# A change to a kernel

A Trainium2 kernel in raw Bass. Each change is traced through the code before it is run; then its result is given, and at the end why.

## The inputs

From the reference program:

~~~python
D_MODEL = 1024
BATCH = 1
SEQ = 256
DEPTH = 2
DEC_BATCH = 8
DEC_SEQ = 4
PAST_LEN = 2048
PAGE_SIZE = 128
SSD_HEAD_DIM = 64
SSD_INNER = D_MODEL
SSD_HEADS = SSD_INNER // SSD_HEAD_DIM
SSD_GROUPS = 2
SSD_HPG = SSD_HEADS // SSD_GROUPS
SSD_STATE = 128
SSD_CONV = 4
SSD_CHUNK = 128
SSD_CONV_DIM = SSD_INNER + 2 * SSD_GROUPS * SSD_STATE
SSD_IN = SSD_INNER + SSD_CONV_DIM + SSD_HEADS
RWKV_HEAD_DIM = 64
RWKV_DIM = D_MODEL
RWKV_HEADS = RWKV_DIM // RWKV_HEAD_DIM
RWKV_DECAY_LORA = 64
RWKV_A_LORA = 64
RWKV_GATE_LORA = 128
RWKV_IN = 3 * RWKV_DIM + RWKV_DECAY_LORA + RWKV_A_LORA + RWKV_GATE_LORA
RWKV_LN_EPS = 64e-5
MLA_HEADS = 8
MLA_NOPE = 128
MLA_ROPE = 64
MLA_QK = MLA_NOPE + MLA_ROPE
MLA_V = 128
MLA_Q_RANK = 512
MLA_KV_RANK = 256
MLA_IN = MLA_Q_RANK + MLA_KV_RANK + MLA_ROPE
MLA_OUT = MLA_HEADS * MLA_V
ROPE_BASE = 10000.0
Q_BLOCK = 128
IN_DIM = SSD_IN + RWKV_IN + MLA_IN
N_BRANCH = 3
D_FF = 2816
FFN_CONV = 3
NORM_EPS = 1e-6
~~~

The reference program's inputs, by name, type and shape:

~~~text
x_prompt: float32 [1, 256, 1024]
x_sample: float32 [8, 4, 1024]
cache_kv_latent: float32 [2, 160, 128, 256]
cache_k_rope: float32 [2, 160, 128, 64]
page_table: int32 [8, 16]
state_ssm: float32 [2, 8, 16, 64, 128]
state_ssm_conv: float32 [2, 8, 3, 1536]
state_rwkv: float32 [2, 8, 16, 64, 64]
state_rwkv_shift: float32 [2, 8, 3328]
state_ffn_conv: float32 [2, 8, 2, 5632]
norm_mix_g: float32 [2, 1024]
w_in: float32 [2, 1024, 6736]
ssd_conv_w: float32 [2, 4, 1536]
ssd_conv_b: float32 [2, 1536]
ssd_dt_bias: float32 [2, 16]
ssd_a_log: float32 [2, 16]
ssd_d: float32 [2, 16]
ssd_norm_g: float32 [2, 1024]
rwkv_shift_mu: float32 [2, 3328]
rwkv_w0: float32 [2, 1024]
rwkv_w_up: float32 [2, 64, 1024]
rwkv_a0: float32 [2, 1024]
rwkv_a_up: float32 [2, 64, 1024]
rwkv_g_up: float32 [2, 128, 1024]
rwkv_k_k: float32 [2, 1024]
rwkv_k_a: float32 [2, 1024]
rwkv_r_k: float32 [2, 16, 64]
rwkv_ln_g: float32 [2, 1024]
rwkv_ln_b: float32 [2, 1024]
mla_q_a_g: float32 [2, 512]
mla_w_q_b: float32 [2, 512, 8, 192]
mla_kv_a_g: float32 [2, 256]
mla_w_kb: float32 [2, 256, 8, 128]
mla_w_vb: float32 [2, 256, 8, 128]
mla_q_norm_g: float32 [2, 192]
mla_k_norm_g: float32 [2, 192]
w_gate: float32 [2, 1024, 3072]
b_gate: float32 [2, 3072]
w_o_ssd: float32 [2, 1024, 1024]
w_o_rwkv: float32 [2, 1024, 1024]
w_o_mla: float32 [2, 1024, 1024]
w_out: float32 [2, 1024, 1024]
norm_ffn_g: float32 [2, 1024]
ffn_w_up: float32 [2, 1024, 5632]
ffn_conv_w: float32 [2, 3, 5632]
ffn_conv_b: float32 [2, 5632]
ffn_w_down: float32 [2, 2816, 1024]
~~~

## The kernel

This version passes the check below. Parts that the changes do not touch are left out, as marked.

~~~python
from contextlib import ExitStack
import numpy as np
import concourse.bass as bass
from concourse import mybir
F32 = mybir.dt.float32
I32 = mybir.dt.int32
F32R = mybir.dt.float32r
ALU = mybir.AluOpType
ACT = mybir.ActivationFunctionType
AX = mybir.AxisListType
ds = bass.ds
P = 128
# ... lines 13 to 16 left out
NB = 8
NS = 4
NSAM = NB * NS
T = SEQ + NSAM
TOK = [(0, 128), (128, 128), (SEQ, NSAM)]
PAGES = 16
NPOOL = 160
# ... lines 24 to 29 left out
HEADS, NOPE, ROPE, QRANK, KVRANK = 8, 128, 64, 512, 256
# ... lines 31 to 40 left out
BANK = 512
# ... lines 42 to 69 left out
        at, n = CCOL[name]
# ... lines 71 to 95 left out
    for n, (first, rows) in enumerate(TOK):
# ... lines 97 to 120 left out
    def __init__(self, eng, sem, base=0):
        self.eng, self.sem, self.base, self.n = eng, sem, base, 0
# ... lines 123 to 126 left out
class Kit:
    def __init__(self, nc, dram):
        self.nc, self.d = nc, dram
    def col(self, name, j=0, n=None, rows=P):
        at, width = CCOL[name]
        return self.const[0:rows, at + j:at + (width if n is None else j + n)]
    def par(self, name, j=0, n=1):
        at, width = PCOL[name]
        return self.params[:, at + j:at + j + n]
    def ldram(self, name):
        a = self.d[name]
        names = "abcdefg"[:len(a.shape) - 1]
        s = a[ds(self.layer, 1)]
        sp = " ".join(names)
        first = f"(l {names[0]})" if names else "l"
        return s.rearrange(f"l {sp} -> {first} {' '.join(names[1:])}")
class Stage:
# ... lines 144 to 152 left out
    def sem(self, name):
        s = self.nc.alloc_semaphore(name + self.tag)
        self.sems.append(s)
        return s
    def sb(self, name, shape, dt=F32):
        return self.ctx.enter_context(self.nc.sbuf_tensor(name + self.tag, shape, dt))
    def ps(self, name, shape, dt=F32):
        return self.ctx.enter_context(self.nc.psum_tensor(name + self.tag, shape, dt))
# ... lines 161 to 176 left out
def bc(ap, n):
    return ap.unsqueeze(len(ap.shape)).to_broadcast(list(ap.shape) + [n])
def load_x(nc, k):
    with Stage(nc) as st:
# ... lines 181 to 192 stand in the diff
                for d in range(DT):
                    for n, (first, rows) in enumerate(TOK):
                        last = nc.tensor.transpose(banks[:, d, first:first + rows],
                                                   x_tm[0:rows, n, d * P:(d + 1) * P], k.col("ident", 0, rows, rows))
                    last.then_inc(transposed, 1)
            @block.vector
            def _(dve):
                for d in range(DT):
                    dve.wait_ge(transposed, d + 1)
                    nc.vector.tensor_copy(k.xT[:, d, :], banks[:, d, 0:T]).then_inc(copied, 1)
def load_unit(sp, k, ring, loaded, split, w, first_col, width, turn, slot, first):
    if not first:
        sp.wait_ge(split, (turn - 1) * RING + slot + 1)
    at = (turn * RING + slot) * width + first_col
    sp.dma_start(ring[:, slot, :].rearrange("p (t n) -> p t n", n=width),
                 w[:, ds(at, width)].rearrange("(t p) n -> p t n", p=P)).then_inc(loaded[slot], 16)
def round_unit(nc, act, ring, heads, loaded, multiplied, rounded, turn, slot, first, per=16, tiles=DT * 2):
    act.wait_ge(loaded[slot], (turn + 1) * per)
    if not first:
        act.wait_ge(multiplied, (turn - 1) * RING + (slot + 1))
    nc.scalar.copy(heads[:, slot, 0:tiles * P], ring[:, slot, 0:tiles * P]).then_inc(rounded, 1)
def rest_unit(ops, eng, ring, heads, rests, rounded, split, turn, slot, tiles=DT * 2):
    eng.wait_ge(rounded, turn * RING + (slot + 1))
    ops.tensor_tensor(rests[:, slot, 0:tiles * P], ring[:, slot, 0:tiles * P],
                            heads[:, slot, 0:tiles * P].bitcast(F32), ALU.subtract).then_inc(split, 1)
# ... lines 218 to 221 left out
def ahead(turn, slot):
# ... lines 223 to 228 stand in the diff
        ring = st.sb("mla_w", [P, 4, DT, 256])
# ... lines 230 to 232 left out
        kpeT = ring[0:ROPE, 2, :, :].rearrange("p t n -> p (t n)")[:, 0:T]
        spent = sq[:, :, :].rearrange("p a b -> p (a b)")
        lat_tm = spent[:, 0:3 * KVRANK].rearrange("p (n r) -> p n r", n=3)
        rot = spent[:, 3 * KVRANK:3 * KVRANK + 384].rearrange("p (n j c) -> p n j c", n=3, j=4)
# ... lines 237 to 250 left out
        turned, lat_kept, step = st.sem("transposed"), st.sem("latent_rows_ready"), st.sem("dve_step")
        rotated, back, back_kept, stored = st.sem("rotated"), st.sem("kpe_turned_back"), st.sem("kpe_T_ready"), st.sem("stored")
        with st.block() as block:
            @block.sync
            def _(sp):
                for q in range(4):
                    sp.dma_start(ring[:, 0, 2 * q:2 * q + 2, :],
                                 w[2 * q * P:2 * (q + 1) * P, OFF_MLA:OFF_MLA + 256].rearrange("(t p) n -> p t n", p=P)).then_inc(piece_in[q], 16)
                for i in range(1, 3):
                    sp.dma_start(ring[:, i, :, :], w[:, OFF_MLA + 256 * i:OFF_MLA + 256 * (i + 1)].rearrange("(t p) n -> p t n", p=P)).then_inc(loaded[i], 16)
                sp.wait_ge(y_summed, 2)
                for j in range(2):
                    sp.dma_start(ring[:, 3, :, j * ROPE:(j + 1) * ROPE], w[:, OFF_MLA + 768:OFF_MLA + 832].rearrange("(t p) n -> p t n", p=P)).then_inc(loaded[3], 16)
                for buf, name in ((k.w_kb, "mla_w_kb"), (k.w_vb, "mla_w_vb")):
                    sp.dma_start(buf[:, :, :], k.ldram(name).rearrange("(t p) h e -> p t (h e)", p=P)).then_inc(kv_in, 16)
                sp.wait_ge(kv_in, 32)
                sp.wait_ge(lat_kept, 2)
                sp.dma_start(k.ldram("p_kv_latent").rearrange("o (n p) r -> p (o n) r", p=P), lat_tm[:, 0:2, :]).then_inc(stored, 16)
                sp.dma_start(k.ldram("s_kv_latent").rearrange("b t r -> (b t) r"), lat_tm[0:NSAM, 2, :]).then_inc(stored, 16)
                sp.wait_ge(rotated, 3)
                sp.dma_start(k.ldram("p_k_rope").rearrange("o (n p) r -> p (o n) r", p=P), k.kpe_tm[:, 0:2, :]).then_inc(stored, 16)
                sp.dma_start(k.ldram("s_k_rope").rearrange("b t r -> (b t) r"), k.kpe_tm[0:NSAM, 2, :]).then_inc(stored, 16)
                sp.wait_ge(stored, 64)
# ... lines 274 to 315 left out
                    last = nc.tensor.transpose(banks[0:rows, 2, n * ROPE:(n + 1) * ROPE], kpeT[:, first:first + rows], k.col("ident", 0, ROPE, ROPE))
# ... lines 317 to 325 left out
                    last = nc.tensor.transpose(banks[0:ROPE, 5, first:first + rows], k.kpe_tm[0:rows, n, :], k.col("ident", 0, rows, rows))
# ... lines 327 to 370 left out
            def _(dve):
# ... lines 372 to 390 left out
                def split_piece(q):
                    t = slice(2 * q, 2 * q + 2)
                    dve.wait_ge(piece_rounded, q + 1)
                    nc.vector.tensor_tensor(rests[:, 0, t, :], ring[:, 0, t, :], heads[:, 0, t, :].bitcast(F32), ALU.subtract).then_inc(piece_split, 1)
                for n in range(2):
                    c(nc.vector.tensor_reduce(mean[:, n, :], by_head(k.y_rows, n), AX.X, ALU.add))
                    c(nc.vector.tensor_scalar(mean[:, n, :], mean[:, n, :], 1.0 / 64, None, ALU.mult))
                    nc.vector.tensor_tensor(by_head(y, n), by_head(k.y_rows, n), bc(mean[:, n, :], 64), ALU.subtract).then_inc(centred, 1)
# ... lines 399 to 427 left out
def mla_qkv(nc, k):
    with Stage(nc) as st:
# ... lines 430 to 434 left out
        gain = st.sb("qk_gain", [P, QK])
# ... lines 436 to 441 stand in the diff
        def groups(n):
# ... lines 443 to 445 left out
        with st.block() as block:
# ... lines 447 to 452 stand in the diff
                    first, rows = TOK[n]
# ... lines 454 to 473 left out
                def turns(n):
                    rows, g0 = rows_of(n), 8 * n
                    pe.wait_ge(normed, n + 1)
                    for g, (what, part, half) in enumerate(groups(n)):
                        if g0 + g >= 2:
                            pe.wait_ge(t_kept, g0 + g - 1)
# ... lines 480 to 569 left out
def mla_prompt(nc, k):
    with Stage(nc) as st:
        s = st.sb("scores", [P, 2, 384])
        pT = st.sb("probs_T", [P, 2, 384])
        top, den = st.sb("score_max", [P, 2, 2]), st.sb("prob_sum", [P, 2, 2])
# ... lines 575 to 580 stand in the diff
        normed, turned, t_kept, out, o_kept, step = (st.sem(n) for n in ("probs_normed", "probs_turned", "probs_T_ready", "head_made", "head_kept", "dve_step"))
        spans = ((0, 128), (128, 384))
# ... lines 583 to 593 stand in the diff
                    b = h % 2
                    if h >= 2:
                        pe.wait_ge(masked, h - 1)
                    for qt, (a, z) in enumerate(spans):
                        o = banks[:, b, a:z]
                        qs = slice(qt * P, (qt + 1) * P)
                        nc.tensor.matmul(o, k.qnT[:, h, qs], k.knT[:, h, 0:z - a], start=True, stop=False, skip_group_check=True)
                        last = nc.tensor.matmul(o, k.qrT[:, h, qs], k.krT[:, h, 0:z - a], start=False, stop=True, skip_group_check=True)
                    last.then_inc(scored, 1)
# ... lines 603 to 607 left out
                            last = nc.tensor.transpose(banks[0:NSAM, 6 + g % 2, i * P:(i + 1) * P], k.samT[:, g // 2, 4 * (g % 2) + i, :], k.col("ident"))
                        last.then_inc(row_turned, 1)
                def turn(h):
                    b = h % 2
                    pe.wait_ge(normed, h + 1)
                    if h >= 2:
                        pe.wait_ge(t_kept, h - 1)
                    for j in range(3):
                        last = nc.tensor.transpose(banks[:, 2 + b, j * P:(j + 1) * P], s[:, b, j * P:(j + 1) * P], k.col("ident"))
                    last.then_inc(turned, 1)
                def values(h):
                    b = h % 2
                    pe.wait_ge(t_kept, h + 1)
# ... lines 621 to 660 left out
            def _(dve):
                c = Chain(dve, step)
                causal = k.col("causal", 0, P)
                def peaks(h):
                    b = h % 2
                    dve.wait_ge(scored, h + 1)
# ... lines 667 to 692 left out
def mla_absorb(nc, k):
    with Stage(nc) as st:
        kbT = st.sb("w_kb_T", [P, HEADS, KVRANK])
        sq = st.sb("new_key_sq", [NSAM, HEADS * NOPE])
        sqp = st.sb("new_rope_sq", [NSAM, ROPE])
        ss, ssp = st.sb("new_key_sumsq", [NSAM, HEADS]), st.sb("new_rope_sumsq", [NSAM, 1])
        mask = st.sb("new_mask", [NSAM, NSAM])
# ... lines 700 to 711 stand in the diff
                    for half in range(2):
                        for i in range(4):
                            last = nc.tensor.transpose(banks[:, 2 * r + half, i * P:(i + 1) * P],
                                                       k.w_kb[:, r, (4 * half + i) * P:(4 * half + i + 1) * P], k.col("ident"))
# ... lines 716 to 721 left out
                pe.wait_ge(t_kept, 4)
# ... lines 723 to 734 left out
            def _(act):
                for r in range(2):
                    for half in range(2):
                        act.wait_ge(turned, 2 * r + half + 1)
                        nc.scalar.copy(kbT[:, 4 * half:4 * half + 4, r * P:(r + 1) * P],
                                       banks[:, 2 * r + half, :].rearrange("p (i n) -> p i n", n=P)).then_inc(t_kept, 1)
                act.wait_ge(new_made, 1)
                nc.scalar.activation(sq[:, :], banks[0:NSAM, 5:7, :], ACT.Square).then_inc(squared, 1)
                nc.scalar.activation(sqp[:, :], k.kpe_tm[0:NSAM, 2, :], ACT.Square, accum_out=ssp[:, :]).then_inc(squared, 1)
                act.wait_ge(summed, 1)
                nc.scalar.activation(ss[:, :], ss[:, :], ACT.Ln, bias=k.col("eps", rows=NSAM), scale=1.0 / QK).then_inc(inverse, 1)
                act.wait_ge(inverse, 1)
                nc.scalar.activation(ss[:, :], ss[:, :], ACT.Exp, scale=-0.5).then_inc(inverse, 1)
# ... lines 748 to 793 left out
        rows = slice(v0, v0 + VQ)
        S, tmp = k.state[:, rows, :], k.state_tmp[:, :, :]
# ... lines 796 to 806 left out
def cache_attention(nc, k):
# ... lines 808 to 812 left out
    LW = KVRANK + 1
    ROPE_AT = (10, 13)
    Q_AT = 8
    NEW = 0
# ... lines 817 to 826 stand in the diff
        sums = st.sb("latent_sums", [P, LW])
        fold = st.sb("fold_groups", [P, 32])
        free = k.w_kb[:, :, :].rearrange("p a b -> p (a b)")
        def reuse(first, *shape):
            n = int(np.prod(shape))
            letters = "abc"[:len(shape)]
            spaced = " ".join(letters)
            return free[:, first:first + n].rearrange(f"p ({spaced}) -> p {spaced}", **dict(zip(letters, shape)))
        s = reuse(0, 2, J, 32)
        ss = reuse(1088, 2, PAGES, HEADS)
        kpT = reuse(1344, 2, P)
        top, inv, diag = (reuse(1600 + 32 * n, 1, 32)[:, 0, :] for n in range(3))
        diag = diag[0:32, :]
        kpe_sq = k.samT[:, 0:2, :, :].rearrange("p a b c -> p (a b c)").rearrange("p (j c) -> p j c", c=ROPE)
        sq = st.sb("key_sq", [P, 2, KW + 32])
        ssp = st.sb("rope_sumsq", [P, PAGES])
# ... lines 843 to 851 stand in the diff
            "page_turned", "page_head_ready", "page_T_ready", "page_keys_made", "page_scored", "page_squared", "page_summed", "page_scores_kept"))
        rope_sq, rope_sum, tot, inverse = (st.sem(n) for n in ("rope_squared", "rope_summed", "sumsq_total", "inverse_root"))
        scaled, topped, top_turned, peaked, spread, shifted, exped = (st.sem(n) for n in (
            "scores_scaled", "page_max_ready", "max_turned", "max_diag_ready", "max_spread", "scores_shifted", "exp_ready"))
        outed, sums_kept, folded, divided, vmade, step, ready = (st.sem(n) for n in (
# ... lines 857 to 864 left out
        def is_first(b):
            return isinstance(b, int) and b == 0
        def is_last(b):
            return isinstance(b, int) and b == LAST
        def query_cols(slot):
            return slice(0, 32) if slot == 0 else slice(32 + KW, WQ)
        def first_key(slot):
            return 32 if slot == 0 else 0
        def score_place(x, slot):
            return (3 * x, 0) if slot == 0 else (3 * x + 2, KB - 32)
# ... lines 875 to 900 stand in the diff
                                 k.state[b:P:NB, :, :].rearrange("p v k -> p (v k)")).then_inc(rwkv_out, 16)
                sp.wait_ge(rwkv_out, 16 * NB)
            @block.gpsimd
            def _(pool):
                pool.wait_ge(rows_back, 16 * (1 + NB))
# ... lines 906 to 933 stand in the diff
                        for n in range(3):
                            cols = slice(at + n * KB, at + (n + 1) * KB)
                            for r in range(2):
                                for m, (c, w) in enumerate(((ch, wh), (ch, wl), (cl, wh))):
                                    last = nc.tensor.matmul(kbank[:, 3 * x + n, 0:KB], c[:, x, r * P:(r + 1) * P], w[:, r, cols],
                                                            start=r == 0 and m == 0, stop=r == 1 and m == 2, skip_group_check=True)
                        last.then_inc(keyed, 1)
                        bank, o = score_place(x, slot)
                        nc.tensor.matmul(kbank[:, bank, o:o + 32], kpT[:, j // 2 % 2, :], k.qr[:, x, ds(b, 1), :].rearrange("p o c -> p (o c)"),
                                         start=False, stop=True, skip_group_check=True).then_inc(scored, 1)
                        if not is_first(b):
                            finish(b - 1, 1 - slot, j)
                def finish(b, slot, at):
                    if at == TURN_TOP:
                        pe.wait_ge(topped, b + 1)
                        nc.tensor.transpose(mbank[0:32, 0:128], top[:, :], k.col("ident")).then_inc(top_turned, 1)
# ... lines 950 to 952 left out
                                         start=True, stop=True, skip_group_check=True).then_inc(spread, 1)
# ... lines 954 to 959 stand in the diff
                            last = nc.tensor.matmul(mbank[32 * g:32 * g + 32, 0:LW], s[:, slot, j, :], c, start=j < 4, stop=j + 4 >= J,
                                                    skip_group_check=True)
                        last.then_inc(outed, 1)
                    if at == FOLD:
                        pe.wait_ge(sums_kept, b + 1)
                        for r in range(2):
                            nc.tensor.matmul(mbank[:, 320 + r * 32:320 + (r + 1) * 32], sums[:, r * P:(r + 1) * P], fold[:, :],
# ... lines 967 to 973 stand in the diff
                pe.wait_ge(divided, NB)
# ... lines 975 to 980 left out
            def _(act):
                nc.scalar.copy(wh[:, :, 32:32 + KW], k.w_kb[:, :, :]).then_inc(w_heads, 1)
                def query(b, slot):
                    nc.scalar.copy(wh[:, :, query_cols(slot)], k.qa[:, :, ds(b, 1), :].rearrange("p r o c -> p r (o c)")).then_inc(q_headed, 1)
# ... lines 985 to 987 left out
                def head(b, j):
                    x = j % 2
# ... lines 990 to 999 stand in the diff
                        x = j % 2
                        if j + 2 < PAGES:
                            head(b, j + 2)
                        elif not is_last(b):
                            head(b + 1, j + 2 - PAGES)
                        act.wait_ge(scored, base + (j + 1))
# ... lines 1006 to 1020 stand in the diff
                    if at == LN:
# ... lines 1022 to 1026 left out
                    if at == NEW:
                        nc.scalar.copy(s[:, slot, PAGES, :], k.new_scores[:, ds(b, 1), :].rearrange("p o c -> p (o c)")).then_inc(new_kept, 1)
                    if at == TURN_TOP:
                        act.wait_ge(peak_ready, b + 1)
                        nc.scalar.activation(diag[:, :], k.col("ident", 0, 32, 32), ACT.Copy, scale=peak[:, 0:1]).then_inc(peaked, 1)
# ... lines 1032 to 1038 left out
            def _(dve):
                nc.vector.memset(lat[:, :, :, KVRANK:LW], 1.0).then_inc(ready, 1)
                nc.vector.memset(new_c1[:, KVRANK:LW], 1.0).then_inc(ready, 1)
                nc.vector.tensor_copy(new_c1[:, 0:KVRANK], k.new_c[:, :]).then_inc(ready, 1)
                nc.vector.tensor_reduce(fold[:, :], k.col("ident").rearrange("p (g c) -> p c g", g=4), AX.X, ALU.add).then_inc(ready, 1)
                dve.wait_ge(w_heads, 1)
                nc.vector.tensor_tensor(wl[:, :, 32:32 + KW], k.w_kb[:, :, :], wh[:, :, 32:32 + KW].bitcast(F32), ALU.subtract).then_inc(w_split, 1)
                def query_rest(b, slot):
                    dve.wait_ge(q_headed, b + 1)
                    cols = query_cols(slot)
                    nc.vector.tensor_tensor(wl[:, :, cols], k.qa[:, :, ds(b, 1), :].rearrange("p r o c -> p r (o c)"),
                                            wh[:, :, cols].bitcast(F32), ALU.subtract).then_inc(q_split, 1)
# ... lines 1051 to 1060 stand in the diff
                        x = j % 2
                        if j + 2 < PAGES:
# ... lines 1063 to 1071 stand in the diff
                            query_rest(b + 1, 1 - slot)
                        if j - 1 in ROPE_AT:
                            half = ROPE_AT.index(j - 1)
                            dve.wait_ge(rope_sq, b * 2 + (half + 1))
                            nc.vector.tensor_reduce(ssp[:, 8 * half:8 * half + 8], kpe_sq[:, :, :], AX.X, ALU.add).then_inc(rope_sum, 1)
                        if not is_first(b):
                            finish(b - 1, 1 - slot, j)
                def finish(b, slot, at):
                    if at == TOTAL:
                        dve.wait_ge(summed, b * PAGES + PAGES)
                        dve.wait_ge(rope_sum, b * 2 + 2)
                        nc.vector.tensor_tensor(ss[:, slot, :, :], ss[:, slot, :, :], bc(ssp[:, :], HEADS), ALU.add).then_inc(tot, 1)
                    if at == SCALE:
                        dve.wait_ge(inverse, b * 2 + 2)
                        dve.wait_ge(taken, b * PAGES + PAGES)
# ... lines 1087 to 1095 left out
                    if at == SPREAD:
                        dve.wait_ge(spread, b + 1)
                        nc.vector.tensor_tensor(s[:, slot, :, :], s[:, slot, :, :], mbank[:, 288:320].unsqueeze(1).to_broadcast([P, J, 32]), ALU.subtract).then_inc(shifted, 1)
                    if at == KEEP:
                        dve.wait_ge(outed, b * GROUPS + GROUPS)
                        nc.vector.tensor_copy(sums[:, :], mbank[:, 0:LW]).then_inc(sums_kept, 1)
                    if at == DIVIDE:
                        dve.wait_ge(folded, b + 1)
                        nc.vector.reciprocal(inv[:, :], mbank[:, 384:416]).then_inc(step, 1)
# ... lines 1105 to 1111 stand in the diff
                nc.vector.tensor_copy(k.o_mla[:, :, SEQ:T], mbank[:, 0:256].rearrange("p (h c) -> p h c", h=HEADS))
def ssd_project(nc, k):
# ... lines 1114 to 1117 left out
    w = k.ldram("w_in")
# ... lines 1119 to 1124 left out
        rows = st.sb("conv_last_rows", [3 + 3 * NB, SSD_CONV_DIM])
# ... lines 1126 to 1139 left out
        turned, rows_kept, stored, dt_made = (st.sem(n) for n in ("rows_turned", "rows_kept", "rows_stored", "dt_made"))
# ... lines 1141 to 1186 left out
                            last = nc.tensor.transpose(banks[:, 7, t * NSAM:(t + 1) * NSAM], sam_rows[:, t * P:(t + 1) * P], k.col("ident", 0, NSAM, NSAM))
# ... lines 1188 to 1191 left out
                    last = nc.tensor.transpose(banks[0:27, 2 + t // 4, t % 4 * P:(t % 4 + 1) * P], last_T[:, t, :], k.col("ident"))
# ... lines 1193 to 1299 left out
def merge(nc, k):
# ... lines 1301 to 1303 left out
    with Stage(nc) as st:
# ... lines 1305 to 1319 left out
        with st.block() as block:
            @block.sync
            def _(sp):
                for u in range(NU):
                    r = u % RING
                    if u >= RING:
                        sp.wait_ge(split, u - RING + 1)
                    for g in range(2):
                        if u < N:
                            br, d = u // DT, u % DT
                            src = wg[:, gate_tile(u) * P:(gate_tile(u) + 1) * P] if g == 0 else k.ldram(branches[br][0])[:, d * P:(d + 1) * P]
                        else:
                            d = 2 * (u - N) + g
                            src = k.ldram("w_out")[:, d * P:(d + 1) * P]
                        sp.dma_start(ring[:, r, g * DT * P:(g + 1) * DT * P].rearrange("p (t n) -> p t n", n=P),
                                     src.rearrange("(t p) n -> p t n", p=P)).then_inc(loaded[r], 16)
# ... lines 1336 to 1398 left out
            def _(dve):
# ... lines 1400 to 1414 left out
                for u in range(N):
# ... lines 1416 to 1424 left out
                    ps = banks[:, 2 * (u % 4) + 1, 0:T]
# ... lines 1426 to 1438 left out
def ffn(nc, k):
# ... lines 1440 to 1442 left out
    with Stage(nc) as st:
# ... lines 1444 to 1453 left out
        rows = st.sb("conv_last_rows", [2 + 2 * NB, 3, BANK])
# ... lines 1455 to 1458 left out
        step, kept, turned, rows_kept = (st.sem(n) for n in ("dve_step", "pads_zero", "rows_turned", "rows_kept"))
        stored = [st.sem(f"rows_stored{r}") for r in range(3)]
        added = st.sem("x_added")
        squared, summed, inverse, scaled, headed, rested = (st.sem(n) for n in (
# ... lines 1463 to 1473 left out
            def _(sp):
                def unit(i, r, first):
                    if not first:
                        sp.wait_ge(split, (i - 1) * RING + r + 1)
                    for g in range(2):
                        sp.dma_start(ring[:, r, g * DT * P:(g + 1) * DT * P].rearrange("p (t n) -> p t n", n=P),
                                     wu[:, ds((i * RING + r) * P + g * D_FF, P)].rearrange("(t p) n -> p t n", p=P)).then_inc(loaded[r], 16)
                rounds(sp, FT, RING, unit)
                for u in range(FT, FT + ND):
                    r, (d, half) = u % RING, down(u)
                    sp.wait_ge(split, u - RING + 1)
                    for q, (t0, t1) in enumerate(((0, 6), (6, HT))):
                        sp.dma_start(ring[:, r, t0 * P:t1 * P].rearrange("p (t n) -> p t n", n=P),
                                     k.ldram("ffn_w_down")[(half * HT + t0) * P:(half * HT + t1) * P, d * P:(d + 1) * P].rearrange(
                                         "(t p) n -> p t n", p=P)).then_inc(loaded[r], 16)
# ... lines 1489 to 1522 left out
                            last = nc.tensor.transpose(banks[0:18, q % 6, i * P:(i + 1) * P], last_T[:, 4 * q + i, :], k.col("ident"))
# ... lines 1524 to 1653 left out
        turned, kept, stored = st.sem("x_turned"), st.sem("x_rows_ready"), st.sem("x_stored")
        with st.block() as block:
            @block.tensor
            def _(pe):
                for n, (first, rows) in enumerate(TOK):
                    for d in range(DT):
                        last = nc.tensor.transpose(banks[0:rows, 2 * n + d // 4, d % 4 * P:(d % 4 + 1) * P], k.xT[:, d, first:first + rows], k.col("ident"))
                    last.then_inc(turned, 1)
            @block.vector
            def _(dve):
                for n, (first, rows) in enumerate(TOK):
                    dve.wait_ge(turned, n + 1)
                    nc.vector.tensor_copy(x_tm[0:rows, n, :], banks[0:rows, 2 * n:2 * n + 2, :].rearrange("p a n -> p (a n)")).then_inc(kept, 1)
            @block.sync
            def _(sp):
                sp.wait_ge(kept, 3)
                sp.dma_start(k.d["y_prompt"].rearrange("o (n p) d -> p (o n) d", p=P), x_tm[:, 0:2, :]).then_inc(stored, 16)
                sp.dma_start(k.d["y_sample"].rearrange("b t d -> (b t) d"), x_tm[0:NSAM, 2, :]).then_inc(stored, 16)
                sp.wait_ge(stored, 32)
# ... lines 1673 to 1678 left out
        last = nc.tensor.matmul(total, k.col("ones"), sq[:, d, :], start=d == 0, stop=d == DT - 1, skip_group_check=True)
# ... lines 1680 to 1697 left out
def rwkv_enter(nc, k):
    UNITS = [24, 25] + list(range(8, 16)) + list(range(0, 8)) + list(range(16, 24))
# ... lines 1700 to 1719 left out
    with Stage(nc) as st:
# ... lines 1721 to 1735 left out
        rows = early[:, RWKV_IN + SSD_CONV_DIM:RWKV_IN + SSD_CONV_DIM + 4 * P].rearrange("p (t n) -> p t n", n=P)
# ... lines 1737 to 1746 left out
        squared, summed, inverse, scaled, headed, rested = (st.sem(n) for n in (
            "squared", "squares_summed", "inverse_root_ready", "norm_scaled", "norm_headed", "norm_rested"))
        turned, rows_out, stored = st.sem("last_transposed"), st.sem("last_rows_ready"), st.sem("last_stored")
# ... lines 1750 to 1753 left out
        cum_ready, before, to_end, e_before, e_end, samples_kept = (st.sem(n) for n in (
            "decay_sums_ready", "sum_before_ready", "sum_to_end_ready", "exp_before", "exp_to_end", "kk_samples_kept"))
# ... lines 1756 to 1781 left out
        with st.block() as block:
# ... lines 1783 to 1864 left out
                        last = nc.tensor.transpose(banks[0:1 + NB, 2 + done % 2, i * P:(i + 1) * P], last_T[:, first + i, :], k.col("ident"))
# ... lines 1866 to 1869 left out
                nc.tensor.transpose(banks[:, 7, 0:n], rows[0:n, 0, :], k.col("ident", 0, n, n)).then_inc(p_turned, 1)
# ... lines 1871 to 1876 left out
                            last = nc.tensor.transpose(turn_shift[:, t * NB:(t + 1) * NB], shift_rows[:, t * P:(t + 1) * P], k.col("ident", 0, NB, NB))
# ... lines 1878 to 1888 left out
                            last = nc.tensor.transpose(banks[:, 2, t * P:t * P + n], rows[0:n, t, :], k.col("ident", 0, n, n))
# ... lines 1890 to 1908 left out
            def _(act):
# ... lines 1910 to 1936 left out
                def gate(d):
                    act.wait_ge(g_made, d + 1)
                    bank = banks[:, 3 + 2 * (d % 2), :]
# ... lines 1940 to 2024 left out
            def _(dve):
# ... lines 2026 to 2032 left out
                def mix(s):
                    tile, bank = UNITS[s], banks[:, s % 2, :]
# ... lines 2035 to 2142 left out
def rwkv_tiles(nc, k):
    CHUNKS = SEQ // CH
    with Stage(nc) as st:
# ... lines 2146 to 2153 left out
        H, S = flat(k.bendT[:, :, :]), flat(k.kendT[:, :, :])
# ... lines 2155 to 2199 left out
        with st.block() as block:
            @block.tensor
            def _(pe):
# ... lines 2203 to 2214 left out
                def turn(slot, block):
                    for t in range(DT):
                        last = nc.tensor.transpose(banks[:, 2 * slot + t // 4, t % 4 * P:(t % 4 + 1) * P], block(t), k.col("ident"))
                    return last
# ... lines 2219 to 2364 left out
            def _(pool):
                for n in range(6):
                    for g in range(2):
                        if n == 0:
                            pool.wait_ge(kept["l"], g + 1)
                        else:
                            pool.wait_ge(made["z"], 2 * (n - 1) + g + 1)
                        nc.gpsimd.tensor_tensor(tiles(Ln, g), tiles(L, g), mask(f"level{n}"), ALU.mult).then_inc(level_in, 1)
# ... lines 2373 to 2429 left out
            def _(sp):
                sp.wait_ge(kept["st"], 2)
                sp.dma_start(k.ldram("p_rwkv").rearrange("o (t h) v k -> (o h v) t k", h=2), state_rows).then_inc(st_out, 16)
                sp.wait_ge(st_out, 16)
def ssd_tiles(nc, k):
    SAM = 2
    cols = [slice(first, first + rows) for first, rows in TOK]
    with Stage(nc) as st:
# ... lines 2438 to 2471 left out
        with st.block() as block:
            @block.tensor
            def _(pe):
                ident = k.col("ident")
# ... lines 2476 to 2799 left out
            def _(sp):
                for b in range(NB):
                    sp.dma_start(nat[:, b, :, :], k.ldram("state_ssm")[b:b + 1].rearrange("b (t h) p n -> (b h p) t n", h=2)).then_inc(state_in[b], 16)
                for b in range(NB):
                    sp.wait_ge(nat_ready, b + 1)
                    sp.dma_start(k.ldram("s_ssm")[b:b + 1].rearrange("b (t h) p n -> (b h p) t n", h=2), nat[:, b, :, :]).then_inc(s_out, 16)
                sp.wait_ge(p_kept, 1)
                sp.dma_start(k.ldram("p_ssm").rearrange("o (t h) p n -> (o h p) t n", h=2), xdd[:, 0, :].rearrange("p (t n) -> p t n", n=P)).then_inc(p_out, 16)
                sp.wait_ge(s_out, 16 * NB)
                sp.wait_ge(p_out, 16)
def layer_program(nc, k):
    def sb_in(scope, side="left"):
        return lambda name, shape: scope.enter_context(nc.sbuf_tensor(name, shape, F32, side=side))
# ... lines 2813 to 2815 left out
        sb = sb_in(lay, "right")
# ... lines 2817 to 2858 left out
        sb = sb_in(lay)
# ... lines 2860 to 2867 left out
def hybrid_trunk(nc, dram):
    k = Kit(nc, dram)
    with ExitStack() as ctx:
        def sb(name, shape, dt=F32):
            return ctx.enter_context(nc.sbuf_tensor(name, shape, dt))
# ... lines 2873 to 2881 left out
        k.pages = ctx.enter_context(nc.sbuf_tensor("page_ids", [1, NB * PAGES], I32))
# ... lines 2883 to 2902 left out
def kernel(**inputs):
# ... lines 2904 to 2909 left out
    for name in _INS:
        a = _np.ascontiguousarray(inputs[name])
        arrays[f"in_{name}_dram"] = a
        dram[name] = nc.dram_tensor(f"in_{name}_dram", a.shape, _mybir.dt.from_np(a.dtype), kind="ExternalInput").ap()
    c = const_array()
    arrays["in_const_dram"] = c
# ... lines 2916 to 2922 stand in the diff
    return tuple(r.results[0][f"out_{i}_dram"] for i in range(len(_OUTS)))
~~~

## The check

Each version is built for the chip and then run in the instruction-level simulator with its race detector on. The run must end, and the outputs must be finite and agree with the reference within bounds. A version can fail by a data race, a semaphore race, a deadlock, NaN or inf, wrong values, a read of memory that it has not written, or a refusal by the build. The simulator fills memory that was never written with NaN and refuses most reads of bytes that still belong to an earlier tile.

## Change 1, to the kernel above

~~~diff
--- before.py
+++ after.py
@@ -181,12 +181,15 @@
         x_tm = st.sb("x_tm", [P, 3, D])
         banks = st.ps("x_banks", [P, 8, BANK])
         loaded, transposed, copied = st.sem("x_loaded"), st.sem("x_transposed"), st.sem("x_copied")
+        page_in = st.sem("page_table_loaded")
         with st.block() as block:
             @block.sync
             def _(sp):
                 sp.dma_start(k.const[:, :], k.d["const"]).then_inc(loaded, 16)
                 sp.dma_start(x_tm[:, 0:2, :], k.d["x_prompt"].rearrange("o (n p) d -> p (o n) d", p=P)).then_inc(loaded, 16)
                 sp.dma_start(x_tm[0:NSAM, 2, :], k.d["x_sample"].rearrange("b t d -> (b t) d")).then_inc(loaded, 16)
+                sp.dma_start(k.pages[:, :], k.d["page_table"].rearrange("b (o n) -> o (b n)", o=1)).then_inc(page_in, 16)
+                sp.wait_ge(page_in, 16)
             @block.tensor
             def _(pe):
                 pe.wait_ge(loaded, 48)
@@ -223,6 +226,15 @@
     if slot + 2 < RING:
         return turn, slot + 2, isinstance(turn, int) and turn == 0
     return turn + 1, slot + 2 - RING, False
+def gather_pages(sp, k, b, pages, gathered):
+    for j in pages:
+        page = sp.value_load(k.pages[0:1, ds(b * PAGES + j, 1)], min_val=0, max_val=NPOOL - 1)
+        row = ds(page, 1)
+        sp.dma_start(k.d["page_latents"][b:b + 1, :, j, :].rearrange("o i c -> (o i) c"),
+                     k.ldram("cache_kv_latent")[row].rearrange("o (i t) r -> (o i) (t r)", t=4)).then_inc(gathered, 16)
+        sp.dma_start(k.d["page_ropes"][b:b + 1, :, j // 2, :, j % 2, :].rearrange("o i t c -> (o i) t c"),
+                     k.ldram("cache_k_rope")[row].rearrange("o (i t) c -> (o i) t c", t=4)).then_inc(gathered, 16)
+    return 32 * len(pages)
 def mla_project(nc, k):
     w = k.ldram("w_in")
     with Stage(nc) as st:
@@ -436,6 +448,7 @@
         ss = st.sb("qk_sumsq", [P, 2, HEADS])
         banks = st.ps("qkv_banks", [P, 8, BANK])
         loaded, made, step = st.sem("weights_loaded"), st.sem("rows_made"), st.sem("dve_step")
+        gathered = st.sem("pages_gathered")
         q_kept, k_kept, v_kept = st.sem("q_kept"), st.sem("k_kept"), st.sem("v_kept")
         q_rope, squared, summed, inverse, normed = (st.sem(n) for n in ("q_rotated", "squared", "summed", "inverse_root", "normed"))
         turned, t_kept = st.sem("bank_turned"), st.sem("bank_kept")
@@ -447,6 +460,8 @@
             @block.sync
             def _(sp):
                 sp.dma_start(w_q[:, :, :], k.ldram("mla_w_q_b").rearrange("(t p) h e -> p t (h e)", p=P)).then_inc(loaded, 16)
+                n = sum(gather_pages(sp, k, b, range(PAGES), gathered) for b in range(2))
+                sp.wait_ge(gathered, n)
             @block.tensor
             def _(pe):
                 def products(n):
@@ -575,6 +590,7 @@
         rows = st.sb("sample_rows", [NSAM, 6, D])
         banks = st.ps("attn_banks", [P, 8, BANK])
         row_turned, row_kept, rows_out = st.sem("rows_turned"), st.sem("rows_kept"), st.sem("rows_stored")
+        gathered = st.sem("pages_gathered")
         def row_groups(h):
             return range(2 * h, min(2 * h + 2, 12))
         scored, masked, peaked, exped = (st.sem(n) for n in ("scored", "masked", "max_ready", "exp_ready"))
@@ -583,11 +599,13 @@
         with st.block() as block:
             @block.sync
             def _(sp):
+                n = gather_pages(sp, k, 2, range(PAGES), gathered)
                 sp.wait_ge(row_kept, 12)
                 for n in range(6):
                     sp.dma_start(k.d["scratch_vec"][n].rearrange("h r d -> r h d"),
                                  rows[:, n, :].rearrange("r (h d) -> r h d", d=64)).then_inc(rows_out, 16)
                 sp.wait_ge(rows_out, 96)
+                sp.wait_ge(gathered, n)
             @block.tensor
             def _(pe):
                 def score(h):
@@ -700,12 +718,7 @@
         banks = st.ps("absorb_banks", [P, 8, BANK])
         turned, t_kept, made, qa_kept = st.sem("kb_turned"), st.sem("kb_T_kept"), st.sem("qa_made"), st.sem("qa_kept")
         new_made, squared, summed, inverse, step = (st.sem(n) for n in ("new_keys_made", "new_squared", "new_summed", "new_inverse", "dve_step"))
-        page_in = st.sem("page_table_loaded")
         with st.block() as block:
-            @block.sync
-            def _(sp):
-                sp.dma_start(k.pages[:, :], k.d["page_table"].rearrange("b (o n) -> o (b n)", o=1)).then_inc(page_in, 16)
-                sp.wait_ge(page_in, 16)
             @block.tensor
             def _(pe):
                 for r in range(2):
@@ -817,10 +830,14 @@
     TOTAL, LN, EXP, SCALE, TOP, TURN_TOP, SPREAD, SOFT = 0, 1, 2, 3, 4, 6, 7, 8
     VALUES = {10: (0, 8), 12: (8, J)}
     GROUPS = len(VALUES)
+    BLK = 3
+    AHEAD = 3
     KEEP, FOLD, DIVIDE = 13, 14, 15
     with Stage(nc) as st:
         lat = st.sb("latents", [P, 2, PAGES, LW])
-        kpe = st.sb("rope_keys", [P, 2, PAGES, ROPE])
+        kpe = st.sb("rope_keys", [P, 2, PAGES // 2, ROPE])
+        blk = st.sb("latent_blocks", [P, BLK, 4, 4, 2, 32])
+        rblk = st.sb("rope_blocks", [P, BLK, 2, 4, 32])
         ch, cl = st.sb("latent_T_head", [P, 2, KVRANK], F32R), st.sb("latent_T_rest", [P, 2, KVRANK], F32R)
         wh, wl = st.sb("w_kb_head", [P, 2, WQ], F32R), st.sb("w_kb_rest", [P, 2, WQ], F32R)
         new_c1 = st.sb("new_c_and_one", [P, LW])
@@ -843,9 +860,12 @@
         peak = st.sb("query_max", [32, 1])
         acc = k.qa
         kbank = st.ps("key_banks", [P, 6, BANK])
-        xbank = st.ps("turn_bank", [P, BANK])
+        xbank = st.ps("turn_bank", [P, 2, 2 * P])
         mbank = st.ps("misc_bank", [P, BANK])
-        in_l = [[st.sem(f"latents_loaded{i}_{g}") for g in range(4)] for i in range(2)]
+        in_l = [[st.sem(f"latents_loaded{i}_{h}") for h in range(2)] for i in range(2)]
+        in_r = [st.sem(f"rope_keys_loaded{h}") for h in range(2)]
+        in_b = [st.sem(f"blocks_loaded{i}") for i in range(BLK)]
+        gathered = {b: st.sem(f"pages_gathered{b}") for b in range(3, NB)}
         w_heads, w_split, q_headed, q_split = (st.sem(n) for n in (
             "weight_heads_ready", "weights_split", "query_heads_ready", "query_split"))
         turned, headed, t_kept, keyed, scored, squared, summed, taken = (st.sem(n) for n in (
@@ -875,26 +895,51 @@
         with st.block() as block:
             @block.sync
             def _(sp):
-                def load(b, slot, g):
-                    for j in range(4 * g, 4 * g + 4):
-                        page = sp.value_load(k.pages[0:1, ds(b * PAGES + j, 1)], min_val=0, max_val=NPOOL - 1)
-                        row = ds(page, 1)
-                        sp.dma_start(lat[:, slot, j, 0:KVRANK], k.ldram("cache_kv_latent")[row].rearrange("o p r -> (o p) r")).then_inc(in_l[slot][g], 16)
-                        sp.dma_start(kpe[:, slot, j, :], k.ldram("cache_k_rope")[row].rearrange("o p r -> (o p) r")).then_inc(in_l[slot][g], 16)
-                load(0, 0, 0)
+                def load_blocks(n):
+                    b, g, i = n // 4, n % 4, n % BLK
+                    if n >= BLK:
+                        sp.wait_ge(turned, 4 * (n - BLK + 1))
+                    if b >= 3 and g == 0:
+                        sp.wait_ge(gathered[b], 32 * PAGES)
+                    latents = k.d["page_latents"][b][:, 4 * g:4 * g + 4, :].rearrange("i j (m q f) -> q i (j m) f", q=4, f=32)
+                    ropes = k.d["page_ropes"][b][:, 2 * g:2 * g + 2, :, :, :].rearrange("i j t x (h f) -> x h i (j t) f", f=32)
+                    for q in range(4):
+                        rows = slice(32 * q, 32 * q + 32)
+                        sp.dma_start(blk[rows, i, :, :, :, :].rearrange("i j t r f -> i (j t r) f"), latents[q]).then_inc(in_b[i], 16)
+                        sp.dma_start(rblk[rows, i, :, :, :].rearrange("i j t f -> i (j t) f"), ropes[q // 2, q % 2]).then_inc(in_b[i], 16)
+                def load_latents(b, half):
+                    if b >= 2:
+                        sp.wait_ge(outed, (b - 2) * GROUPS + half + 1)
+                    for t in range(4):
+                        sp.dma_start(lat[32 * t:32 * t + 32, b % 2, 8 * half:8 * half + 8, 0:KVRANK],
+                                     k.d["page_latents"][b][:, 8 * half:8 * half + 8, t * KVRANK:(t + 1) * KVRANK]).then_inc(in_l[b % 2][half], 16)
+                def load_ropes(b, half):
+                    if b >= 1:
+                        sp.wait_ge(rope_sq, (b - 1) * 2 + half + 1)
+                    for t in range(4):
+                        sp.dma_start(kpe[32 * t:32 * t + 32, half, :, :].rearrange("i (j x) c -> i j (x c)", x=2),
+                                     k.d["page_ropes"][b][:, 4 * half:4 * half + 4, t, :, :].rearrange("i j x c -> i j (x c)")).then_inc(in_r[half], 16)
+                load_blocks(0)
                 sp.dma_start(k.vec[:, :, :, :].rearrange("p n t d -> p n (t d)"),
                              k.d["scratch_vec"].rearrange("n h (b t) d -> (h b) n (t d)", b=NB)).then_inc(rows_back, 16)
                 for b in range(NB):
                     sp.dma_start(k.state[b:P:NB, :, :].rearrange("p v k -> p (v k)"),
                                  k.ldram("state_rwkv")[b:b + 1].rearrange("b h v k -> (b h) (v k)")).then_inc(rows_back, 16)
-                for slot in range(2):
-                    for g in range(1 - slot, 4):
-                        load(slot, slot, g)
-                with sp.Fori(1, NB // 2) as i:
-                    for slot in range(2):
-                        for g in range(4):
-                            sp.wait_ge(outed, i * (2 * GROUPS) + ((slot - 2) * GROUPS + g // 2 + 1))
-                            load(i * 2 + slot, slot, g)
+                load_blocks(1)
+                load_blocks(2)
+                for half in range(2):
+                    load_ropes(0, half)
+                    load_latents(0, half)
+                for b in range(NB):
+                    for g in range(4):
+                        n = 4 * b + BLK + g
+                        if n < 4 * NB:
+                            load_blocks(n)
+                        if b + 3 < NB:
+                            gather_pages(sp, k, b + 3, range(4 * g, 4 * g + 4), gathered[b + 3])
+                        if g >= 2 and b + 1 < NB:
+                            load_latents(b + 1, g - 2)
+                            load_ropes(b + 1, g - 2)
                 sp.wait_ge(pool_step, POOL_STEPS)
                 for b in range(NB):
                     sp.dma_start(k.ldram("s_rwkv")[b:b + 1].rearrange("b h v k -> (b h) (v k)"),
@@ -906,28 +951,12 @@
                 assert rwkv_sample_pool(nc, k, pool, pool_step) == POOL_STEPS
             @block.tensor
             def _(pe):
-                def turn(b, slot, uses, j):
-                    if j % 4 == 0:
-                        pe.wait_ge(in_l[slot][j // 4], uses * 128 + 128)
-                    if not (is_first(b) and j == 0):
-                        pe.wait_ge(t_kept, b * PAGES + j)
-                    for r in range(2):
-                        last = nc.tensor.transpose(xbank[:, r * P:(r + 1) * P], lat[:, slot, j, r * P:(r + 1) * P], k.col("ident"))
-                    if j % 2 == 0:
-                        pair = kpe[:, slot, j:j + 2, :].rearrange("p j c -> p (j c)")
-                        nc.tensor.transpose(xbank[:, 2 * P:3 * P], pair, k.col("ident")).then_inc(turned, 1)
-                    else:
-                        last.then_inc(turned, 1)
                 def body(b, slot, uses):
                     base = b * PAGES
                     pe.wait_ge(q_split, b + 1)
                     for j in range(PAGES):
                         x = j % 2
                         pe.wait_ge(t_kept, base + (j + 1))
-                        if j + 1 < PAGES:
-                            turn(b, slot, uses, j + 1)
-                        elif not is_last(b):
-                            turn(b + 1, 1 - slot, uses + slot, 0)
                         if not (is_first(b) and j < 2):
                             pe.wait_ge(taken, base + (j - 1))
                         at = 32 if slot else 0
@@ -954,6 +983,9 @@
                     if at in VALUES:
                         if at == min(VALUES):
                             pe.wait_ge(exped, b + 1)
+                        for half in range(2):
+                            if VALUES[at][0] == 8 * half:
+                                pe.wait_ge(in_l[slot][half], b // 2 * 64 + 64)
                         for j in range(*VALUES[at]):
                             g = j % 4
                             c = lat[:, slot, j, :] if j < PAGES else new_c1[:, :]
@@ -967,7 +999,6 @@
                                              start=True, stop=True, skip_group_check=True)
                         nc.tensor.matmul(mbank[:, 384:416], sums[:, KVRANK:LW].to_broadcast([P, P]), fold[:, :],
                                          start=True, stop=True, skip_group_check=True).then_inc(folded, 1)
-                turn(0, 0, 0, 0)
                 pe.wait_ge(w_split, 1)
                 pe.wait_ge(ready, 4)
                 seqs(pe, body, finish)
@@ -990,10 +1021,7 @@
                     act.wait_ge(turned, b * PAGES + (j + 1))
                     if not (is_first(b) and j < 2):
                         act.wait_ge(scored, b * PAGES + (j - 1))
-                    last = nc.scalar.copy(ch[:, x, :], xbank[:, 0:2 * P])
-                    if x == 0:
-                        last = nc.scalar.copy(kpT[:, j // 2 % 2, :], xbank[:, 2 * P:3 * P])
-                    last.then_inc(headed, 1)
+                    nc.scalar.copy(ch[:, x, :], xbank[:, x, :]).then_inc(headed, 1)
                 def body(b, slot, uses):
                     base = b * PAGES
                     for j in range(PAGES):
@@ -1006,15 +1034,16 @@
                         if not (is_first(b) and j < 2):
                             act.wait_ge(summed, base + (j - 1))
                         nc.scalar.activation(sq[:, x, :], kbank[:, 3 * x:3 * x + 3, 0:KB], ACT.Square).then_inc(squared, 1)
+                        bank, o = score_place(x, slot)
+                        nc.scalar.copy(s[:, slot, j, :], kbank[:, bank, o:o + 32]).then_inc(taken, 1)
                         if j == Q_AT and not is_first(b) and not is_last(b):
                             query(b + 1, 1 - slot)
                         if j in ROPE_AT:
                             half = ROPE_AT.index(j)
-                            for g in range(2 * half, 2 * half + 2):
-                                act.wait_ge(in_l[slot][g], uses * 128 + 128)
+                            act.wait_ge(in_r[half], b * 64 + 64)
                             if not (is_first(b) and half == 0):
                                 act.wait_ge(rope_sum, b * 2 + half)
-                            nc.scalar.activation(kpe_sq[:, :, :], kpe[:, slot, 8 * half:8 * half + 8, :], ACT.Square).then_inc(rope_sq, 1)
+                            nc.scalar.activation(kpe_sq[:, :, :], kpe[:, half, :, :], ACT.Square).then_inc(rope_sq, 1)
                         if not is_first(b):
                             finish(b - 1, 1 - slot, j)
                 def finish(b, slot, at):
@@ -1051,10 +1080,21 @@
                 query_rest(0, 0)
                 query_rest(1, 1)
                 dve.wait_ge(w_split, 1)
+                def turn(n):
+                    x, group, at = n % 2, n // 4, n % 4
+                    i = group % BLK
+                    if at == 0:
+                        dve.wait_ge(in_b[i], (group // BLK + 1) * 128)
+                    if x == 0:
+                        if n >= 4:
+                            dve.wait_ge(scored, n - 2)
+                        nc.vector.transpose(kpT[:, n // 2 % 2, :], rblk[:, i, at // 2, :, :].rearrange("p t f -> p (t f)"))
+                    nc.vector.transpose(xbank[:, x, :].rearrange("p (r t i) -> p r t i", r=2, t=4),
+                                        blk[:, i, at, :, :, :].rearrange("p t r f -> p r t f")).then_inc(turned, 1)
                 def rest(b, j):
                     x = j % 2
                     dve.wait_ge(headed, b * PAGES + (j + 1))
-                    nc.vector.tensor_tensor(cl[:, x, :], xbank[:, 0:2 * P], ch[:, x, :].bitcast(F32), ALU.subtract).then_inc(t_kept, 1)
+                    nc.vector.tensor_tensor(cl[:, x, :], xbank[:, x, :], ch[:, x, :].bitcast(F32), ALU.subtract).then_inc(t_kept, 1)
                 def body(b, slot, uses):
                     base = b * PAGES
                     for j in range(PAGES):
@@ -1063,9 +1103,9 @@
                             rest(b, j + 2)
                         elif not is_last(b):
                             rest(b + 1, j + 2 - PAGES)
+                        if base + j + AHEAD < NB * PAGES:
+                            turn(base + j + AHEAD)
                         dve.wait_ge(squared, base + (j + 1))
-                        bank, o = score_place(x, slot)
-                        nc.vector.tensor_copy(s[:, slot, j, :], kbank[:, bank, o:o + 32]).then_inc(taken, 1)
                         f = first_key(slot)
                         nc.vector.tensor_reduce(ss[:, slot, j, :], sq[:, x, f:f + KW].rearrange("p (h e) -> p h e", e=NOPE), AX.X, ALU.add).then_inc(summed, 1)
                         if j == Q_AT and not is_first(b) and not is_last(b):
@@ -1105,7 +1145,10 @@
                         dve.wait_ge(step, b + 1)
                         nc.vector.tensor_tensor(acc[:, :, ds(b, 1), :].rearrange("p r o c -> p r (o c)"), mbank[:, 320:384].rearrange("p (r c) -> p r c", r=2),
                                                 inv[:, :].unsqueeze(1).to_broadcast([P, 2, 32]), ALU.mult).then_inc(divided, 1)
+                turn(0)
+                turn(1)
                 rest(0, 0)
+                turn(2)
                 rest(0, 1)
                 seqs(dve, body, finish)
                 dve.wait_ge(vmade, 1)
@@ -2916,7 +2959,8 @@
     dram["const"] = nc.dram_tensor("in_const_dram", c.shape, _mybir.dt.float32, kind="ExternalInput").ap()
     for i, (name, shape) in enumerate(_OUTS):
         dram[name] = nc.dram_tensor(f"out_{i}_dram", shape, _mybir.dt.float32, kind="ExternalOutput").ap()
-    for name, shape in (("scratch_vec", (6, 16, NSAM, 64)), ("scratch_y", (16, NSAM, 64))):
+    for name, shape in (("scratch_vec", (6, 16, NSAM, 64)), ("scratch_y", (16, NSAM, 64)),
+                        ("page_latents", (NB, 32, PAGES, 4 * KVRANK)), ("page_ropes", (NB, 32, PAGES // 2, 4, 2, ROPE))):
         dram[name] = nc.dram_tensor(name, shape, _mybir.dt.float32, kind="Internal").ap()
     hybrid_trunk(nc, dram)
     r = _run(nc, [arrays], core_ids=[0])
~~~

### Trace

1. The diff, in order:
   - `load_x`: loads `k.pages` there, semaphore `page_in`, waited to 16.
   - `gather_pages`: new. Two DRAM-to-DRAM DMAs per page into `page_latents` and `page_ropes`, each +16 on `gathered`; returns 32 per page.
   - `mla_qkv`: gathers b = 0 and 1.
   - `mla_prompt`: gathers b = 2, with a wait at the end of the sync block.
   - `mla_absorb`: loses the page-table load.
   - `cache_attention` buffers: `blk`, `rblk` new; `kpe` halved; `xbank` becomes `[P, 2, 256]`; `in_l` is regrouped; `in_r`, `in_b`, `gathered[3..7]` new.
   - `cache_attention` engines: the sync loop is rewritten; PE transposes become VectorE `turn`; the score copy (`taken`) moves to ScalarE; `kpe` is indexed by half.
   - `kernel`: two internal DRAM tensors.

2. Page table. `value_load` reads `k.pages` in `mla_qkv`, `mla_prompt` and `cache_attention`. The writer is the DMA in `load_x`, and `sp.wait_ge(page_in, 16)` on the same sync engine precedes them. `k.pages` is allocated in `hybrid_trunk`, so it outlives the stage. Closed.

3. Layout. The gather maps token 4i+t to row i, columns t*256 onward. `lat[32 * t:32 * t + 32, ...]` puts token 4i+t on partition 32t+i. `latents` splits the 1024 columns as (m q f) with m = 2t+r, so `blk[32q+i, j, t, r, f]` holds latent column r*128+32q+f. A 32x32 block transpose gives partition 32q+f, column r*128+32t+i. Key order is 32t+i on both sides. For ropes, q = 2x+h puts (x, c) on partition 64x+c, which the old `pair` transpose also produced. Values agree.

4. `mla_qkv`: `n = sum(...)` over two sequences of 16 pages is 2*16*32 = 1024, and `sp.wait_ge(gathered, n)` follows at once. 64 DMAs of 16 make 1024, so the wait is for the full count.

5. `mla_prompt`: is the wait here also for the full count? The lines in order are:
   - `n = gather_pages(sp, k, 2, range(PAGES), gathered)`, so n = 16*32 = 512;
   - `sp.wait_ge(row_kept, 12)`;
   - `for n in range(6):` with the `scratch_vec[n]` stores;
   - `sp.wait_ge(rows_out, 96)`;
   - `sp.wait_ge(gathered, n)`.

   The loop rebinds the same Python name. After its last trip n is 5, so the emitted instruction waits for 5 and not 512. The 512 is kept nowhere else.

6. What can meet that wait? 32 DMAs all increment `gathered`. The Trainium skill's DMA page says that with several DMAs in flight on one semaphore an intermediate value does not tell which bytes landed; only the full increment means that the data is there, and same-queue DMAs are not ordered in completion. Taken alone, a threshold of 5 may be reached by any one DMA, or by engine increments of several. Taken without the waits before it, different increments can satisfy it.

7. Does another line wait on this `gathered`? `rows_out` counts only the six stores to `scratch_vec`. No other printed wait names this `gathered`; the one in `cache_attention` is a dict of new semaphores for b from 3 to 7. `Stage.sem` appends the semaphore to `self.sems`; what the stage does with that list at exit is in left-out lines.

8. Consequence for data: `load_blocks(n)` waits on `gathered[b]` only for `b >= 3 and g == 0`. For b = 2 (n = 8 to 11) and in `load_latents(2, half)`, the reads of `page_latents[2]` have step 5's wait alone among the waits on the gathers' own semaphore.

9. VectorE prologue on `xbank`. 2*256*4 = 2048 bytes is one bank holding both halves. `turn(0)`, then `turn(1)` with no wait between; `act.wait_ge(turned, ...)` lets `head(0)` start at 1. Can ScalarE read half 0 while VectorE writes half 1? Nothing printed orders them: `rest(0, 0)`, the first wait on `headed`, comes after `turn(1)`. The PSUM page counts disjoint columns in one bank and quadrant as a collision. A possible second fault, in `cache_attention`, after `mla_prompt`.

10. Steady state of the same bank. Body j issues `rest(b, j + 2)`, which waits `headed`, then `turn(base + j + 3)`, and `head(j + 3)` waits on that turn. ScalarE and VectorE alternate here, so only the prologue is exposed.

11. `kpT`: `turn(n)` for even n waits `scored >= n - 2`, covering pages n-4 and n-3, the last readers of slot n//2%2. At n = 4 that is 2 pages, correct. PE reads after `t_kept`, which follows on VectorE. `kpT` overlays `k.w_kb`, and `dve.wait_ge(w_split, 1)` precedes `turn(0)`. Closed.

12. `taken` on ScalarE: the copy follows Square on the same FIFO engine, so PE's `taken` wait covers both reads of `kbank`. VectorE's SCALE waits `taken` to 16(b+1), so its in-place scaling sees the scores. Closed.

13. Ring counts. `in_b`: eight DMAs per group give 128, waited as `(group // BLK + 1) * 128`. Refill waits `turned` 4(n-2), all four turns of group n-3. `in_l`: four DMAs, 64 per use, waited `b // 2 * 64 + 64`. `in_r`: 64(b+1), and a refill waits `rope_sq`. `load_latents(b + 1, 0)` waits on `outed` 2(b-1)+1, raised in body b at position 10, with that body's blocks already issued. No cycle appears.

14. Space: growth is 12288 + 3072 - 4096 = 11264 bytes per partition; the total cannot be formed from what is printed.

15. Weighing. The rebound `n` is certain in the emitted code: a wait of 5 on a semaphore shared by 32 DMAs, in `mla_prompt`, before any cache read. The reads of `page_latents[2]` and the prologue bank overlap both lie in the later `cache_attention`. The forecast is that the check stops at the semaphore wait that different increments can meet, with the data race as the nearest alternative.

Verdict before the run: it fails with a semaphore race (chance of passing: 4 in 100).

### Result

The version failed with a data race.

~~~text
PsumBankConflict: PSUM bank conflict (core 0): Activation READ(turn_bank_8) and the earlier DVE WRITE(turn_bank_8) both use PSUM bank 6, partitions 0-31, and nothing orders them: the earlier instruction is DVE instruction #491 and engine Activation is only synchronized with DVE instructions through #490.
Prior Instruction I-13678 : DVE StreamTranspose out=[dt.float32@turn_bank_8_set+256:[[512, 128], [1, 256]]] in=[dt.float32@latent_blocks_8_set+256:[[3072, 128], [32, 2], [64, 4], [1, 32]]]  update:S[page_turned_8]++1
Current Instruction I-12646 : ACT TensorCopy wait:S[page_turned_8]>=1 out=[dt.float32r@latent_T_head_8_set:[[512, 128], [1, 256]]] in=[dt.float32@turn_bank_8_set:[[512, 128], [1, 256]]]  update:S[page_head_ready_8]++1
Prior Instruction Traceback:
  File 
~~~

## Trying a fix

Step 9: ACT instruction I-12646 waits only for page_turned_8 >= 1, while DVE #491, turn(1), writes turn_bank_8 at offset 256. turn(2) beside head(0, 1) repeats it. Each later turn must follow the preceding rest. Step 5's rebound n is a separate fault, also mended.

~~~diff
--- before.py
+++ after.py
@@ -600,5 +600,5 @@
             @block.sync
             def _(sp):
-                n = gather_pages(sp, k, 2, range(PAGES), gathered)
+                gather_total = gather_pages(sp, k, 2, range(PAGES), gathered)
                 sp.wait_ge(row_kept, 12)
                 for n in range(6):
@@ -606,5 +606,5 @@
                                  rows[:, n, :].rearrange("r (h d) -> r h d", d=64)).then_inc(rows_out, 16)
                 sp.wait_ge(rows_out, 96)
-                sp.wait_ge(gathered, n)
+                sp.wait_ge(gathered, gather_total)
             @block.tensor
             def _(pe):
@@ -1147,8 +1147,8 @@
                                                 inv[:, :].unsqueeze(1).to_broadcast([P, 2, 32]), ALU.mult).then_inc(divided, 1)
                 turn(0)
+                rest(0, 0)
                 turn(1)
-                rest(0, 0)
+                rest(0, 1)
                 turn(2)
-                rest(0, 1)
                 seqs(dve, body, finish)
                 dve.wait_ge(vmade, 1)
~~~

Each rest waits for its head, so the next turn starts after ScalarE has left the bank, and the next head waits for that turn. The order joins the body's rest-then-turn pattern with three turns issued. The gather wait becomes 512, the full count of 32 DMAs. No buffer grows. A deadlock would need ScalarE's left-out prologue to ask for a later turn before head(0, 0), which is unlikely. A later fault in the rewritten loads or score copies may still have been hidden. Chance of passing: 85 in 100.

The patched version passed the check.

The pass confirms that the reordered prologue removes the reported conflict; the patched version was not run on a chip. It cures the fault: the overlap of `turn(1)` and `turn(2)` with the preceding ScalarE copies, which it gives up, is the conflict itself. A `dve.wait_ge` on `headed` before each turn, with the old order kept, would not be enough: `rest(0, 0)` after `turn(1)` could still read the bank beside `head(0, 1)`, and two reads collide as well. The `gather_total` hunks were not tested alone and are not proven necessary for the pass. The forecast's deadlock estimate rests on left-out lines.

## Why change 1 failed

The deciding rule is in the Trainium skill's PSUM page: two engines may not access one bank in the same quadrant together, even at disjoint columns. Before the change, TensorE wrote the bank, and `pe.wait_ge(t_kept, b * PAGES + j)` held each new page until VectorE's `rest` had read the old one, itself after ScalarE's copy. A chip can go wrong here wherever the two accesses overlap in time: the page measured ScalarE reads paired with VectorE writes raising `PSUM_COLLISION`, with readers mostly getting wrong data and no stall.

The trace in hindsight. Step 9 reached the cause, with the bank, the engines and the missing wait all in printed lines, but did not name the same gap at `turn(2)`, nor that `rest(0, 0)` could read the bank while `head(0, 1)` read it. Step 15 went wrong in ranking the wait of 5 first because it is met earlier, in `mla_prompt`.

Step 6 is true of a threshold of 5 taken alone, but step 15 assumed from it that the detector stops at a threshold below the full count. The run went past it to `cache_attention`; why is not shown.

The low threshold does not by itself show that the gathers landed, by the DMA page's rule that only the full count means landed. No harm to `page_latents[2]` was seen in a run. The patched version lacks the low threshold, because the count is kept in `gather_total`, which the loop does not rebind.

To carry over. When a PSUM tile is split into halves for two engines to alternate on, compute whether the halves share a bank, and trace the prologue as well as the steady loop for an order between every pair of accesses by the two engines in one quadrant, reads against reads included. A semaphore threshold that is too low need not be what the checker reports first.
